# A change to a kernel

A Trainium2 kernel in raw Bass. Each change is traced through the code before it is run; then its result is given, and at the end why.

## The inputs

From the reference program:

~~~python
D_MODEL = 2048
BATCH = 1
SEQ = 512
DEPTH = 1
HEAD_DIM = 128
DN_HEADS = 6
DIL_HEADS = 4
NSA_HEADS = 6
DN_WIDTH = DN_HEADS * HEAD_DIM
DIL_WIDTH = DIL_HEADS * HEAD_DIM
NSA_WIDTH = NSA_HEADS * HEAD_DIM
MIX_WIDTH = DN_WIDTH + DIL_WIDTH + NSA_WIDTH
DN_CONV = 4
DN_CHUNK = 64
DT_MIN = 1e-3
DT_MAX = 1e-1
DIL_PATTERNS = ((128, 1), (512, 4), (2048, 16))
NSA_KV_GROUPS = 2
NSA_Q_PER_KV = NSA_HEADS // NSA_KV_GROUPS
CMP_LEN = 32
CMP_STRIDE = 16
CMP_HIDDEN = 256
SLC_BLOCK = 64
SLC_TOPK = 16
SLC_LOCAL = 2
SLC_Q_BLOCK = 32
WIN = 512
NSA_KV_COLS = 3 * 2 * NSA_KV_GROUPS * HEAD_DIM
NSA_GATE_COLS = 3 * NSA_HEADS
IN_COLS = 3 * DN_WIDTH + DN_WIDTH + 2 * DN_HEADS + 3 * DIL_WIDTH + NSA_WIDTH + NSA_KV_COLS + NSA_GATE_COLS
REL_BUCKETS = 32
REL_MAX_DIST = 2048
N_BIAS_HEADS = DIL_HEADS + NSA_HEADS
D_FF = 5632
FFN_CONV = 3
Q_BLOCK = 128
EPS = 1e-6
NEG = -1e30
kernel_name = 'hybrid_deltanet_dilated_nsa_convffn'
_drawn_inputs = setup_inputs
def setup_inputs(seed: int = 0) -> dict:
    key = jax.random.key(seed)
    ks = jax.random.split(key, 17)
    f32 = jnp.float32
    L = DEPTH
    def nrm(k, shape, scale):
        return jax.random.normal(k, shape, f32) * scale
    dt = jnp.exp(jax.random.uniform(ks[5], (L, DN_HEADS), f32, minval=math.log(DT_MIN), maxval=math.log(DT_MAX)))
    return {
        'x': nrm(ks[0], (BATCH, SEQ, D_MODEL), 1.0),
        'norm1_g': 1.0 + nrm(ks[1], (L, D_MODEL), 0.02),
        'w_in': nrm(ks[2], (L, D_MODEL, IN_COLS), D_MODEL ** -0.5),
        'dn_conv': nrm(ks[3], (L, DN_CONV, 3 * DN_WIDTH), DN_CONV ** -0.5),
        'dn_a_log': jnp.log(jax.random.uniform(ks[4], (L, DN_HEADS), f32, minval=1.0, maxval=16.0)),
        'dn_dt_bias': dt + jnp.log(-jnp.expm1(-dt)),
        'dn_norm_g': 1.0 + nrm(ks[6], (L, HEAD_DIM), 0.02),
        'cmp_pos': nrm(ks[7], (L, 2, CMP_LEN, HEAD_DIM), 0.02),
        'cmp_w1': nrm(ks[8], (L, 2, CMP_LEN * HEAD_DIM, CMP_HIDDEN), (CMP_LEN * HEAD_DIM) ** -0.5),
        'cmp_w2': nrm(ks[9], (L, 2, CMP_HIDDEN, HEAD_DIM), CMP_HIDDEN ** -0.5),
        'w_out': nrm(ks[10], (L, MIX_WIDTH, D_MODEL), MIX_WIDTH ** -0.5),
        'norm2_g': 1.0 + nrm(ks[11], (L, D_MODEL), 0.02),
        'ffn_up': nrm(ks[12], (L, D_MODEL, 2 * D_FF), D_MODEL ** -0.5),
        'ffn_conv': nrm(ks[13], (L, FFN_CONV, 2 * D_FF), FFN_CONV ** -0.5),
        'ffn_down': nrm(ks[14], (L, D_FF, D_MODEL), D_FF ** -0.5),
        'rel_bias': nrm(ks[15], (N_BIAS_HEADS, REL_BUCKETS), 0.2),
        'final_g': 1.0 + nrm(ks[16], (D_MODEL,), 0.02),
    }
def setup_inputs(seed=0):
    import zlib
    import numpy as np
    out = dict(_drawn_inputs(seed))
    spreads = {}
    factors = {'norm1_g': 4.112,
     'dn_norm_g': 7.334,
     'cmp_pos': 64.0,
     'norm2_g': 12.345,
     'final_g': 8.441,
     'rel_bias': 4.345}
    for name, (base, spread) in spreads.items():
        noise = np.random.default_rng([zlib.crc32(name.encode()), seed]).standard_normal(out[name].shape)
        drawn = base * np.exp(spread * noise) if base else spread * noise
        out[name] = jnp.asarray(drawn.astype(out[name].dtype))
    for name, factor in factors.items():
        out[name] = (out[name] * factor).astype(out[name].dtype)
    return out
~~~

## The kernel

This version passes the check below. Parts that the changes do not touch are left out, as marked.

~~~python
import math
from contextlib import ExitStack, contextmanager
from itertools import islice
import numpy as np
import concourse.bass as bass
from concourse import mybir
F32 = mybir.dt.float32
F32R = mybir.dt.float32r
ALU = mybir.AluOpType
ACT = mybir.ActivationFunctionType
AX = mybir.AxisListType
P = 128
SEQ = 512
D_MODEL = 2048
HD = 128
TB = SEQ // P
KT = D_MODEL // P
DN_H, DIL_H, NSA_H, NSA_G = 6, 4, 6, 2
NSA_R = NSA_H // NSA_G
CHUNK = 128
N_CHUNK = SEQ // CHUNK
D_FF = 5632
FT = D_FF // P
GT = 4
N_GROUP = FT // GT
CMP_LEN, CMP_STRIDE, CMP_HID = 32, 16, 256
N_CMP = (SEQ - CMP_LEN) // CMP_STRIDE + 1
BUCKETS, REL_MAX = 32, 2048
EPS = 1e-6
SCALE = HD ** -0.5
BIG = 1e30
FILL_NORM, FILL_A, FILL_AT, FILL_Y, FILL_D, FILL_UW, FILL_C = 10, 2, 3, 2, 2, 3, 2
# ... lines 33 to 36 left out
YLEN = 1024
FFN_UNIT = 4 * DN_H + 3 * DIL_H + 6 * NSA_G + 2 * 4 + NSA_H + KT
C_G, C_BETA, C_GC, C_BG, C_KD = range(5)
LEVELS = (2, 4, 8, 16, 32, 64)
(K_ID, K_ONE, K_TRI, K_ML, K_MU, K_M1, K_M1T) = range(7)
# ... lines 42 to 48 stand in the diff
        self.n, self.reg, self.per = 0, None, 0
    def at(self, k=0, div=1, scale=1):
        v = scale * ((self.n + k) // div)
# ... lines 52 to 58 left out
def repeat(engine, times, *counts):
    with engine.Fori(0, times) as i:
        for c, per, _ in counts:
# ... lines 62 to 67 left out
def program(nc, t):
    with ExitStack() as ctx:
        def sem(name):
            return ctx.enter_context(nc.semaphore(name))
        def sb(c, name, shape, dt=F32):
            return c.enter_context(nc.sbuf_tensor(name, shape, dt))
        h_hi = sb(ctx, "h_hi", [P, KT, SEQ], F32R)
        h_lo = sb(ctx, "h_lo", [P, KT, SEQ], F32R)
# ... lines 76 to 82 left out
        eps_t = sb(ctx, "eps_t", [P, 1])
        one_t = sb(ctx, "one_t", [P, 1])
        bank = [ctx.enter_context(nc.psum_tensor(f"bank{i}", [P, QW], F32)) for i in range(8)]
        PB, W = bank[:4], bank[4:]
        ident, ones = cst[:, K_ID, :], cst[:, K_ONE, :]
        ob = [sb(ctx, f"head_out{g}", [P, SEQ]) for g in range(NSA_G)]
        mix_d = nc.dram_tensor("mix_scratch", (KT, P, SEQ), F32).ap()
        row_d = nc.dram_tensor("bias_row", (DIL_H + NSA_H, YLEN), F32)
        rows_d = nc.dram_tensor("bias_rows", (DIL_H + NSA_H, P, YLEN), F32)
# ... lines 92 to 98 left out
        def load_unit(sp):
            if sp_u.n >= 2:
                sp.wait_ge(lo_done, sp_u.at(-1, scale=4))
            u = sp_u.at()
            s = sp_u.n % 2
            src = t["weights"][u, :, :] if sp_u.reg is None else t["weights"][bass.ds(u, 1), :, :]
            if sp_u.reg is not None:
                src = src.rearrange("u p n -> p (u n)")
            sp.dma_start(raw_of(sp_u.n)[:, s, :], src).then_inc(raw_in[s], 16)
            sp_u.n += 1
# ... lines 109 to 140 left out
        def step(ins):
            ins.then_inc(dve_chain, 1)
            dve_c.n += 1
        def settle(dve):
            dve.wait_ge(dve_chain, dve_c.at())
        def link(dve, ins):
            step(ins)
            settle(dve)
# ... lines 149 to 156 left out
        def project(pe, pb, kt, tiles=None):
# ... lines 158 to 168 left out
        def filler(pe, units, before=None, first=0):
            steps = iter([(u, kt) for u in range(first, units) for kt in range(KT)])
            def fill(n):
                for u, kt in islice(steps, n):
                    if kt == 0 and before is not None:
                        before(u)
                    project(pe, u, kt)
# ... lines 176 to 183 left out
        def spread_bias(sp, heads):
            sp.wait_ge(stored, STORED2)
            for h in heads:
                src = bass.AP(tensor=row_d, offset=h * YLEN, ap=[[0, P], [1, YLEN]])
                sp.dma_start(rows_d.ap()[h, :, :], src).then_inc(rows_in, 16)
        def load_table(sp, tab, heads, width):
            sp.wait_ge(rows_in, 16 * (DIL_H + NSA_H))
            for i, h in enumerate(heads):
                src = bass.AP(tensor=rows_d, offset=h * P * YLEN + P - 1, ap=[[YLEN - 1, P], [1, width]])
                sp.dma_start(tab[:, i, :], src).then_inc(table_in, 16)
# ... lines 194 to 200 left out
        with ExitStack() as c1, nc.Block() as block:
# ... lines 202 to 208 left out
            def _(sp):
# ... lines 210 to 230 left out
            def _(pool):
                nc.gpsimd.memset(eps_t[:], EPS).then_inc(const_ready, 1)
                nc.gpsimd.memset(one_t[:], 1.0).then_inc(const_ready, 1)
            @block.scalar
            def _(act):
# ... lines 236 to 254 left out
            def _(dve):
# ... lines 256 to 273 left out
            def _(pe):
# ... lines 275 to 284 left out
        with ExitStack() as c2, nc.Block() as block:
            names = ("gb qp kp vp zs qT kT kbg kdec vb m1 D DT EG qg A AT T U Y attnT u wT vn sk osc cr").split()
            B = {n: sb(c2, f"dn_{n}", [P, SEQ]) for n in names}
            LT = sb(c2, "dn_LT", [P, len(LEVELS), SEQ])
# ... lines 289 to 296 left out
            st, sk = sb(c2, "small_t", [N_SMALL, SEQ]), sb(c2, "small_tok", [P, TB, N_SMALL])
# ... lines 298 to 308 left out
            (g_rep, grow_ps, conv_v, z_free, silu_a, sqr_a, norm_ps, root_a, qk_n, tr_ps, tr_used, masks_v, decay_a,
             kk_ps, qk_ps, a_v, at_ps, at_a, lt_g, t_v, u_v, y_ps, y_a, d_ps, uw_ps, uw_a, ready_v, v_ps, vn_v,
             s_ps, s_v, o_a, osc_v, o_ps, o_v) = (
                sem(f"dn_{n}") for n in (
                    "g_rep grow_ps conv_v z_free silu_a sqr_a norm_ps root_a qk_n tr_ps tr_used masks_v decay_a "
# ... lines 314 to 319 stand in the diff
                for kt in range(KT):
                    for n, (a, b) in enumerate(((sw_hi, h_hi), (sw_lo, h_hi), (sw_hi, h_lo))):
                        m = nc.tensor.matmul(W[0][0:N_SMALL, :], a[:, kt, :], b[:, kt, :],
# ... lines 323 to 336 left out
            def rms_act(act):
                act.wait_ge(ss_ps, 1)
                nc.scalar.activation(r_row[:], W[3][:], ACT.Sqrt, bias=eps_t[:], scale=1.0 / D_MODEL).then_inc(r_root, 1)
            def rms_dve(dve):
                dve.wait_ge(r_root, 1)
                nc.vector.reciprocal(r_row[:], r_row[:]).then_inc(r_ok, 1)
# ... lines 343 to 359 left out
            def small_act(act):
# ... lines 361 to 371 left out
                nc.scalar.activation(ax[:], ax[:], ACT.Ln, bias=one_t[:]).then_inc(g_a, 1)
# ... lines 373 to 376 left out
            def small_dve(dve):
# ... lines 378 to 382 left out
                nc.vector.tensor_tensor(sk[:], W[1][:, 0:TB * 32].rearrange("p (b c) -> p b c", b=TB)[:, :, 0:N_SMALL],
                                        bc(r_col[:], N_SMALL), ALU.mult).then_inc(sm_tok, 1)
# ... lines 385 to 388 left out
                link(dve, nc.vector.tensor_scalar(eb[:], eb[:], 1.0, None, ALU.add))
                step(nc.vector.reciprocal(tok[:, :, C_BETA, :], eb[:]))
                link(dve, nc.vector.tensor_scalar(gate[:], gate[:], 1.0, None, ALU.add))
                step(nc.vector.reciprocal(gate[:], gate[:]))
                link(dve, nc.vector.scalar_tensor_tensor(gr[:], xa[:], 0.0, ax[:], ALU.max, ALU.add))
                link(dve, nc.vector.scalar_tensor_tensor(gr[:], gr[:], -1.0, bc(ab[:, 0, :], TB), ALU.mult, ALU.mult))
# ... lines 395 to 397 left out
                link(dve, nc.vector.tensor_copy(tok[:, :, C_GC, :], W[2][:, 0:DN_H * TB].rearrange("p (h b) -> p h b", h=DN_H)))
# ... lines 399 to 401 left out
                link(dve, nc.vector.tensor_tensor(tok[:, :, C_BG, :], tok[:, :, C_BG, :], tok[:, :, C_BETA, :], ALU.mult))
            def dn_pe(pe, h, next_units, first=False, last=False):
# ... lines 404 to 410 left out
                fill = filler(pe, next_units, bank_read)
                pe.wait_ge(g_rep, h + 1)
                for b in range(TB):
                    m = nc.tensor.matmul(W[0][:, b * P:(b + 1) * P], B["gb"][:, b * P:(b + 1) * P],
                                         cst[:, K_TRI, :], start=True, stop=True)
                m.then_inc(grow_ps, 1)
# ... lines 417 to 424 stand in the diff
                    pe.wait_ge(osc_v, h)
                    turn_out(pe, PB[2])
                for b in range(TB):
# ... lines 428 to 448 stand in the diff
                    m = nc.tensor.transpose(W[0][:, b * P:(b + 1) * P], B["A"][:, b * P:(b + 1) * P], ident)
                m.then_inc(at_ps, 1)
                fill(FILL_AT)
                for lv in range(NL):
                    pe.wait_ge(lt_g, NL * h + lv + 1)
                    pe.wait_ge(t_v, NL * h + lv + 1)
                    if lv == 0:
                        pe.wait_ge(tr_used, 2 * h + 2)
                    for b in range(TB):
                        c = slice(b * P, (b + 1) * P)
                        m = nc.tensor.matmul(W[1][:, c], LT[:, lv, c], B["T"][:, c], start=True, stop=True)
                    m.then_inc(y_ps, 1)
                    fill(FILL_Y)
# ... lines 462 to 468 stand in the diff
                            m = nc.tensor.matmul(W[2][:, c], B["U"][:, c], B["Y"][:, c], start=True, stop=True)
                        m.then_inc(d_ps, 1)
                    for b in range(TB):
# ... lines 472 to 477 stand in the diff
                    c = slice(b * P, (b + 1) * P)
                    m = nc.tensor.matmul(W[2][:, c], B["kbg"][:, c], B["U"][:, c], start=True, stop=True)
                m.then_inc(uw_ps, 1)
                for b in range(TB):
                    c = slice(b * P, (b + 1) * P)
                    m = nc.tensor.matmul(W[1][:, c], B["U"][:, c], B["vb"][:, c], start=True, stop=True)
                m.then_inc(uw_ps, 1)
                fill(FILL_UW)
                for c in range(N_CHUNK):
                    cc = slice(c * CHUNK, (c + 1) * CHUNK)
                    if c == 0:
                        pe.wait_ge(uw_a, 2 * h + 2)
                        pe.wait_ge(ready_v, 2 * h + 2)
# ... lines 491 to 493 left out
                    nc.tensor.matmul(W[3][:, cc], B["qg"][:, cc], S[:], start=True, stop=False)
                    fill(FILL_C)
# ... lines 496 to 498 left out
                    nc.tensor.matmul(W[3][:, cc], B["attnT"][:, cc], B["vn"][:, cc],
                                     start=False, stop=True).then_inc(s_ps, 1)
                    fill(FILL_C)
                fill(1000)
                if last:
# ... lines 504 to 509 left out
            def silu_part(act, h):
                for i, n in enumerate(("qp", "kp", "vp")):
# ... lines 512 to 514 left out
                    if i < 2:
                        nc.scalar.activation(B[("Y", "sk")[i]][:], B[n][:], ACT.Square).then_inc(sqr_a, 1)
# ... lines 517 to 520 left out
            def conv_steps(dve, h):
                step(nc.vector.tensor_copy(hg[:], of_head(tok, h)[:, C_G, :]))
                link(dve, nc.vector.tensor_copy(cw[:], of_head(cwa, h)))
                nc.vector.tensor_copy(v3(B["gb"][:]), bc(hg[:], P)).then_inc(g_rep, 1)
                yield
                for i, n in enumerate(("qp", "kp", "vp")):
# ... lines 527 to 529 left out
                    nc.vector.tensor_tensor(B["cr"][:], PB[i][:], r_row[:], ALU.mult).then_inc(raw_v, 1)
                    yield
                    dve.wait_ge(raw_v, 3 * h + i + 1)
                    step(nc.vector.tensor_scalar(B[n][:], B["cr"][:], cw[:, i, 3:4], None, ALU.mult))
                    yield
                    for k in (1, 2, 3):
                        settle(dve)
                        ins = nc.vector.scalar_tensor_tensor(
                            B[n][:, k:SEQ], B["cr"][:, 0:SEQ - k], cw[:, i, 3 - k:4 - k], B[n][:, k:SEQ],
                            ALU.mult, ALU.add)
                        if k < 3:
                            step(ins)
# ... lines 542 to 544 left out
            def dn_act(act, h, splits, last):
                left = [splits]
                def sp_hi(n):
# ... lines 548 to 556 stand in the diff
                nc.scalar.activation(B["D"][:], B["D"][:], ACT.Exp, scale=-1.0).then_inc(decay_a, 1)
                nc.scalar.activation(B["DT"][:], B["DT"][:], ACT.Exp).then_inc(decay_a, 1)
                sp_hi(2)
                act.wait_ge(at_ps, h + 1)
                nc.scalar.activation(B["AT"][:], W[0][:], ACT.Copy).then_inc(at_a, 1)
                act.wait_ge(z_free, h + 1)
                nc.scalar.activation(B["zs"][:], B["zs"][:], ACT.Silu).then_inc(zs_a, 1)
                sp_hi(2)
                for lv in range(NL):
                    act.wait_ge(y_ps, NL * h + lv + 1)
                    nc.scalar.activation(B["Y"][:], W[1][:], ACT.Copy).then_inc(y_a, 1)
                    sp_hi(1)
                for i, n in enumerate(("wT", "u")):
                    act.wait_ge(uw_ps, 2 * h + i + 1)
                    nc.scalar.activation(B[n][:], W[2 - i][:], ACT.Copy).then_inc(uw_a, 1)
                sp_hi(16)
                if not last:
                    silu_part(act, h + 1)
                act.wait_ge(s_ps, 2 * N_CHUNK * (h + 1))
                for b in range(TB):
                    alink(act, nc.scalar.activation(trash[:], W[3][:, b * P:(b + 1) * P], ACT.Square,
# ... lines 578 to 583 stand in the diff
                dve.wait_ge(zs_a, h + 1)
                nc.vector.scalar_tensor_tensor(ob[0][:], src[:], ng[:], B["zs"][:], ALU.mult, ALU.mult)\
                    .then_inc(o_v, 1)
                dve.wait_ge(o_v, h + 2)
            def dn_dve(dve, h, splits, last, first=False):
                left = [min(splits, EARLY)]
                def sp_lo(n):
                    n = min(n, left[0])
# ... lines 592 to 602 stand in the diff
                link(dve, nc.vector.tensor_tensor(v3(B["m1"][:]), v3(W[0][:]), bc(hp[:, C_GC, :], P), ALU.subtract))
                step(nc.vector.tensor_tensor(v3(B["D"][:]), v3(B["m1"][:]), c3b(K_ML), ALU.add))
                nc.vector.tensor_tensor(v3(B["DT"][:]), v3(B["m1"][:]), c3b(K_MU), ALU.add).then_inc(masks_v, 1)
                dve.wait_ge(tr_ps, 2 * h + 1)
                nc.vector.tensor_tensor(v3(B["vb"][:]), v3(W[3][:]), bc(hp[:, C_BETA, :], P), ALU.mult)\
# ... lines 608 to 614 stand in the diff
                dve.wait_ge(a_v, h + 1)
                link(dve, nc.vector.tensor_tensor(v3(B["T"][:]), v3(B["A"][:]), c3b(K_M1), ALU.mult))
                nc.vector.tensor_tensor(v3(B["T"][:]), c3b(K_ID), v3(B["T"][:]), ALU.subtract).then_inc(t_v, 1)
                dve.wait_ge(q_used, 16 * h + 16)
                nc.vector.tensor_tensor(B["zs"][:], PB[3][:], r_row[:], ALU.mult).then_inc(z_free, 1)
                dve.wait_ge(tr_ps, 2 * h + 2)
                step(nc.vector.tensor_tensor(v3(B["kbg"][:]), v3(W[1][:]), bc(hp[:, C_BG, :], P), ALU.mult))
                nc.vector.tensor_tensor(v3(B["kdec"][:]), v3(W[1][:]), bc(hp[:, C_KD, :], P), ALU.mult)\
                    .then_inc(tr_used, 1)
                sp_lo(1)
# ... lines 625 to 633 stand in the diff
                        dve.wait_ge(d_ps, (2 * NL - 1) * h + 2 * lv + 1)
                        dve.wait_ge(u_v, (NL + 1) * h + lv + 1)
                        nc.vector.tensor_tensor(B["T"][:], B["T"][:], W[2][:], ALU.subtract).then_inc(t_v, 1)
                        dve.wait_ge(d_ps, (2 * NL - 1) * h + 2 * lv + 2)
# ... lines 638 to 645 stand in the diff
                sp_lo(16)
                dve.wait_ge(uw_a, 2 * h + 2)
                for c in range(N_CHUNK):
                    cc = slice(c * CHUNK, (c + 1) * CHUNK)
# ... lines 650 to 655 left out
                    nc.vector.scalar_tensor_tensor(S[:], S[:], B["EG"][:, end:end + 1], W[2][:, 0:P],
                                                   ALU.mult, ALU.add).then_inc(s_v, 1)
                    for _ in range(4):
# ... lines 659 to 661 left out
                for _ in convs:
                    pass
                dve.wait_ge(o_a, h + 1)
                link(dve, nc.vector.reciprocal(rms[:], rms[:]))
                nc.vector.tensor_tensor(v3(B["osc"][:]), v3(W[3][:]), bc(rms[:], P), ALU.mult).then_inc(osc_v, 1)
                if last:
                    head_out(dve, h, W[1])
            def dn_pool(pool, h):
                for lv in range(NL):
                    pool.wait_ge(at_a, h + 1)
                    nc.gpsimd.tensor_tensor(v3(LT[:, lv, :]), v3(B["AT"][:]), c3b(K_LV + lv), ALU.mult)\
# ... lines 673 to 677 left out
            def _(sp):
# ... lines 679 to 694 left out
            def _(pool):
# ... lines 696 to 698 left out
            def _(pe):
                fill = filler(pe, 4, first=2)
# ... lines 701 to 714 left out
            def _(act):
# ... lines 716 to 727 left out
            def _(dve):
# ... lines 729 to 756 left out
        def attend_pe(pe, n, k, q, v, lg, PT, out, start, stop, fill, fills, after=None):
# ... lines 758 to 802 left out
        def attend_act(act, n, lg, nm, den, PT, first, split):
# ... lines 804 to 810 left out
            for b in range(TB):
                act.wait_ge(att_m, 4 * n + b + 1)
                nc.scalar.activation(lg[:, b, 0:(b + 1) * P], lg[:, b, 0:(b + 1) * P], ACT.Exp,
                                     bias=nm[:, b:b + 1], accum_out=den[:, b:b + 1]).then_inc(att_e, 1)
# ... lines 815 to 820 left out
        with ExitStack() as c3, nc.Block() as block:
# ... lines 822 to 828 left out
            def dil_pe(pe, n):
                fill = filler(pe, 3)
# ... lines 831 to 842 left out
            def dil_act(act, n):
# ... lines 844 to 848 left out
            def dil_dve(dve, n, hd):
                settle(dve)
                dve.wait_ge(q_used, Q3 + 12 * n)
                nc.vector.scalar_tensor_tensor(qs[:], PB[0][:], SCALE, r_row[:], ALU.mult, ALU.mult).then_inc(q_ev, 1)
                nc.vector.tensor_tensor(ks[:], PB[1][:], r_row[:], ALU.mult).then_inc(k_ev, 1)
# ... lines 854 to 858 left out
                def bias(a, e):
# ... lines 860 to 869 left out
            def _(sp):
# ... lines 871 to 876 left out
            def _(pe):
# ... lines 878 to 881 left out
            def _(act):
# ... lines 883 to 886 left out
            def _(dve):
# ... lines 888 to 895 left out
        m_hi, m_lo = sem("mix_hi"), sem("mix_lo")
        MIX_EARLY = [*range(DN_H + DIL_H)] + [DN_H + DIL_H + NSA_R * g + r for r in range(NSA_R - 1) for g in range(NSA_G)]
        MIX_LATE = [DN_H + DIL_H + NSA_R * g + NSA_R - 1 for g in range(NSA_G)]
        MIX_ORDER = MIX_EARLY + MIX_LATE
# ... lines 900 to 905 left out
        WO_PAIR = [(u, kt) for q in range(4) for u in range(2) for kt in range(4 * q, 4 * q + 4)]
        def mix_hi(act, i):
# ... lines 908 to 914 left out
        def mix_lo(dve, i):
            kt = MIX_ORDER[i]
            dve.wait_ge(m_hi, i + 1)
            nc.vector.tensor_tensor(h_lo[:, kt, :], mix_src(i), h_hi[:, kt, :].bitcast(F32), ALU.subtract)\
                .then_inc(m_lo, 1)
        with ExitStack() as c4, nc.Block() as block:
# ... lines 921 to 923 left out
            kT = [[sb(c4, f"nsa_k{br}{g}", [P, SEQ]) for g in range(NSA_G)] for br in range(2)]
# ... lines 925 to 934 left out
            lc, pt_mid = sb(c4, "cmp_lg", [P, NSA_G, TB, N_CMP]), sb(c4, "cmp_PT", [NC2, NSA_G, SEQ])
# ... lines 936 to 948 left out
            def evicted(engine, u):
                if u in V_UNITS:
                    engine.wait_ge(v_ev, V_UNITS.index(u) + 1)
                else:
                    engine.wait_ge(kx_ev, K_UNITS.index(u) + 1)
            Q_CMP = Q4 + 4 * (UNITS - 3)
# ... lines 955 to 963 stand in the diff
                        project(pe, u, kt)
                return fill
            def nsa_pe(pe, r, last):
                fill = wo_filler(pe) if last else filler(pe, 2)
                pe.wait_ge(q_ev, 2 * r + 2)
# ... lines 969 to 976 left out
                def step_scores(t):
                    g, br = group(t // TB)
                    scores(n0 + t // TB, t % TB, qs[g], kT[br][g])
                def values(i):
                    g, br = group(i)
                    pe.wait_ge(att_pt, 4 * (n0 + i) + TB)
                    for sb_ in range(TB):
                        m = nc.tensor.matmul(PB[2 + g][:, sb_ * P:SEQ], vt[br][g][:, sb_, :], PT[:, sb_, sb_ * P:SEQ],
# ... lines 985 to 989 left out
                fill(0 if last else 8)
# ... lines 991 to 1016 left out
            def mix_step(split, engine):
                if mixed[split] < len(MIX_EARLY):
                    split(engine, mixed[split])
                    mixed[split] += 1
            def nsa_act(act, r, last):
                left = [4 if last else 8]
                def sp_hi(k):
                    k = min(k, left[0])
                    left[0] -= k
                    split_hi(act, k)
                for g in range(NSA_G):
                    for b in range(TB):
                        act.wait_ge(c_m, 2 * r + g + 1)
                        ins = nc.scalar.activation(lc[:, g, b, :], lc[:, g, b, :], ACT.Exp, bias=nmc[:, g, b:b + 1],
# ... lines 1031 to 1036 left out
                def exps(t):
                    b = t % TB
                    act.wait_ge(att_m, 4 * n0 + t + 1)
                    nc.scalar.activation(lg[:, b, 0:(b + 1) * P], lg[:, b, 0:(b + 1) * P], ACT.Exp,
                                         bias=nm[:, b:b + 1], accum_out=den[:, b:b + 1]).then_inc(att_e, 1)
# ... lines 1042 to 1050 left out
                if not last:
                    sp_hi(1)
                for g in range(NSA_G):
# ... lines 1054 to 1074 stand in the diff
                    dve.wait_ge(q_used, Q_HEAD + 8 * r - 4 * (1 - g))
                    nc.vector.scalar_tensor_tensor(qs[g][:], PB[g][:], SCALE, r_row[:], ALU.mult, ALU.mult).then_inc(q_ev, 1)
                    c0 = 3 * (NSA_R * g + r)
                    src = gate[:, c0:c0 + 3, :] if isinstance(c0, int) else gate[:, bass.ds(c0, 3), :]
                    step(nc.vector.tensor_copy(gs[:, 3 * g:3 * g + 3, :], src))
                settle(dve)
            def nsa_dve(dve, r, last):
                left = [4 if last else 8]
# ... lines 1083 to 1086 left out
                def bias_of(g):
                    hd = NSA_R * g + r
                    def bias(a, e, s=1):
# ... lines 1090 to 1092 left out
                    return bias
                for g in range(NSA_G):
                    dve.wait_ge(c_s, 2 * r + g + 1)
                    for b in range(TB):
                        a = TW_DIL - P - P * b + CMP_LEN - 1
                        ins = nc.vector.tensor_tensor(lc[:, g, b, :], W[g][:, b * N_CMP:(b + 1) * N_CMP],
                                                      bias_of(g)(a, a + CMP_STRIDE * (N_CMP - 1) + 1, CMP_STRIDE), ALU.add)
                        step(ins)
                    settle(dve)
                    link(dve, nc.vector.tensor_reduce(nmc[:, g, :], lc[:, g], AX.X, ALU.max, negate=True))
# ... lines 1103 to 1113 left out
                if not last:
                    sp_lo(1)
                for g in range(NSA_G):
                    dve.wait_ge(c_e, 2 * r + g + 1)
                    link(dve, nc.vector.tensor_scalar(denc[:, g, :], denc[:, g, :], 1e-30, None, ALU.max))
                    link(dve, nc.vector.reciprocal(denc[:, g, :], denc[:, g, :]))
                    link(dve, nc.vector.tensor_tensor(denc[:, g, :], denc[:, g, :], gs[:, 3 * g, :], ALU.mult))
                    nc.vector.tensor_tensor(lc[:, g], lc[:, g], bc(denc[:, g, :], N_CMP), ALU.mult).then_inc(c_p, 1)
                for t in range(STEPS):
# ... lines 1123 to 1136 stand in the diff
                    dve.wait_ge(att_p, 4 * (N4 + 4 * (r + 1)))
                    take_q(dve, r + 1)
                dve.wait_ge(stored, 16 * (DN_H + DIL_H) + STORED2 + 32 * r)
# ... lines 1140 to 1144 left out
            def _(sp):
# ... lines 1146 to 1150 left out
                for r in range(NSA_R):
                    load_units(sp, (Q_HEAD + 8 * min(r + 1, NSA_R - 1) + AHEAD + 3) // 4 + (r == NSA_R - 1))
                    if r == NSA_R - 1:
                        sp.wait_ge(q_used, Q_HEAD + 8 * r)
                        sp.wait_ge(stored, 16 * (DN_H + DIL_H + NSA_G * r) + STORED2)
                        load_mix(sp, range(0, DN_H + DIL_H), m_in[0])
# ... lines 1157 to 1162 stand in the diff
            @block.tensor
            def _(pe):
                def turn_v(i):
# ... lines 1166 to 1169 left out
                for u in range(3, UNITS):
# ... lines 1171 to 1174 left out
                    if u - 1 in V_UNITS:
                        turn_v(V_UNITS.index(u - 1))
                for i in range(2):
                    pe.wait_ge(cb_l, i + 1)
                    evicted(pe, UNITS - 2 + i)
                    for q in range(W1Q):
                        s = pe_q.n % RING
                        pe.wait_ge(lo_done, pe_q.at(1))
                        for ll in range(2):
                            l = 2 * q + ll
                            for n, (a, b) in enumerate(((cb_hi[i], w_hi), (cb_lo[i], w_hi), (cb_hi[i], w_lo))):
# ... lines 1186 to 1192 left out
                fill = filler(pe, 2)
# ... lines 1194 to 1223 left out
            def _(act):
                for u in range(UNITS):
                    if u in V_UNITS:
                        act.wait_ge(q_used, Q4 - 12 + 4 * (u + 1))
                        if u in V_UNITS[2:]:
                            act.wait_ge(kv_tr, V_UNITS.index(u) - 1)
# ... lines 1230 to 1245 left out
            def _(dve):
                dve.wait_ge(par4, 32)
                def take_v(i):
                    dve.wait_ge(kv_tr, i + 1)
                    nc.vector.tensor_tensor(vt[i // 2][i % 2][:], W[i][:].rearrange("p (b n) -> p b n", b=TB),
                                            bc(r_col[:], P), ALU.mult).then_inc(kv_vt, 1)
                def blocks(i):
                    for g in range(NSA_G):
                        for a in range(2):
                            src = lg[:, 2 * i + g, CMP_STRIDE * a:CMP_STRIDE * (a + N_CMP)]\
                                .rearrange("p (c l) -> p c l", l=CMP_STRIDE)
                            dst = cb[:, CMP_STRIDE * a:CMP_STRIDE * (a + 1), g * N_CMP:(g + 1) * N_CMP]\
                                .rearrange("p l c -> p c l")
                            pp = pos[:, i, None, CMP_STRIDE * a:CMP_STRIDE * (a + 1)].to_broadcast([P, N_CMP, CMP_STRIDE])
                            ins = nc.vector.tensor_tensor(dst, src, pp, ALU.add)
# ... lines 1261 to 1268 left out
                for u in range(UNITS):
                    if u in K_UNITS:
                        dve.wait_ge(q_used, Q4 - 12 + 4 * (u + 1))
                        nc.vector.tensor_tensor(KV_DST[u], PB[u % 4][:], r_row[:], ALU.mult).then_inc(kx_ev, 1)
# ... lines 1273 to 1316 left out
        def h2_low(dve, d):
            dve.wait_ge(h2_a, d + 1)
            nc.vector.scalar_tensor_tensor(h2[d][1], x1[:, d, :], g2[:, d:d + 1], h2[d][0].bitcast(F32),
                                           ALU.mult, ALU.subtract).then_inc(h2_v, 1)
# ... lines 1321 to 1331 left out
        with nc.Block() as block:
            @block.sync
            def _(sp):
                for c in range(CG):
                    sp.dma_start(x1[:, 4 * c:4 * c + 4, :], t["x_t"][:, 4 * c:4 * c + 4, :]).then_inc(xr_in, 16)
                sp.dma_start(g2[:], t["g2"]).then_inc(g2_in, 16)
                sp.dma_start(fg[:], t["final_g"]).then_inc(g2_in, 16)
                load_units(sp, FFN_UNIT)
# ... lines 1340 to 1346 stand in the diff
                    pe.wait_ge(wo_free, d + 1)
                    for kt in range(KT):
                        project(pe, d % 4, kt)
            @block.scalar
            def _(act):
                for i in range(len(MIX_EARLY), KT):
                    mix_hi(act, i)
# ... lines 1354 to 1363 left out
            def _(dve):
                dve.sem_inc(wo_free, 4)
                for i in range(len(MIX_EARLY), KT):
                    mix_lo(dve, i)
                dve.wait_ge(m_lo, KT)
# ... lines 1369 to 1381 left out
        with ExitStack() as c7, nc.Block() as block:
# ... lines 1383 to 1393 left out
            def up_pe(pe, g, first=False):
                for j in range(GT):
                    for v in range(2):
# ... lines 1397 to 1402 left out
                        if first and j == 0 and v == 0:
                            pe.wait_ge(ss_v, KT + 1)
                            nc.tensor.matmul(W[0][:], ones, ssq[:], start=True, stop=True).then_inc(r2_ps, 1)
# ... lines 1406 to 1422 left out
            def up_act(act, g, q_start, first=False):
                for j in range(GT):
                    split_hi(act, 8)
                    for v, dst in ((0, cg), (1, cv)):
# ... lines 1427 to 1435 left out
                        nc.scalar.activation(dst, us[v], ACT.Copy, scale=fwg[:, v, 2, j:j + 1]).then_inc(tap_a, 1)
# ... lines 1437 to 1440 left out
            def up_dve(dve, g, q_start, first=False):
                g4 = g * GT
                for v in range(2):
                    for k in range(3):
                        src = fw[:, v, k, g4:g4 + GT] if isinstance(g, int) else \
# ... lines 1446 to 1452 left out
                for j in range(GT):
                    split_lo(dve, 8)
                    for v, dst in ((0, cg), (1, cv)):
                        if first and j == 0 and v == 0:
                            dve.wait_ge(r2_root, 1)
                            nc.vector.reciprocal(r2[:], r2[:]).then_inc(r2_ok, 1)
                            dve.wait_ge(r2_ok, 1)
                        dve.wait_ge(q_used, q_start + 8 * j + 4 * v + 4)
                        nc.vector.tensor_tensor(us[v], PB[2 * (j % 2) + v][:], r2[:], ALU.mult).then_inc(up_free, 1)
# ... lines 1462 to 1465 left out
                        nc.vector.scalar_tensor_tensor(dst[:, 2:SEQ], us[v][:, 0:SEQ - 2], fwg[:, v, 0, j:j + 1],
                                                       dst[:, 2:SEQ], ALU.mult, ALU.add).then_inc(conv_v7, 1)
# ... lines 1468 to 1470 left out
                    nc.vector.tensor_tensor(gf, cg, cv, ALU.mult).then_inc(prod_v, 1)
# ... lines 1472 to 1474 left out
            def down_dve(dve, g, q_start, last=False):
                for c in range(CG):
                    if not (last and c == CG - 1):
                        split_lo(dve, 4)
                    for b in range(4):
# ... lines 1480 to 1484 left out
                        dst = x1[:, 4 * c + b, :]
                        nc.vector.tensor_tensor(dst, dst, W[b][:], ALU.add).then_inc(dn_free, 1)
# ... lines 1487 to 1496 left out
            def _(sp):
# ... lines 1498 to 1504 left out
            def _(pe):
# ... lines 1506 to 1512 left out
                nc.tensor.matmul(W[0][:], ones, ssq[:], start=True, stop=True).then_inc(fin_ps, 1)
            UPQ, DNQ = 8 * GT, 4 * CG
            @block.scalar
            def _(act):
# ... lines 1517 to 1533 left out
                nc.scalar.activation(r2[:], W[0][:], ACT.Sqrt, bias=eps_t[:], scale=1.0 / D_MODEL).then_inc(fin_root, 1)
            @block.vector
            def _(dve):
# ... lines 1537 to 1553 left out
                nc.vector.reciprocal(r2[:], r2[:]).then_inc(fin_ok, 1)
# ... lines 1555 to 1600 left out
        for part in range(4):
            columns(w_in, part * dn_w + h * HD)
    for h in range(DIL_H):
        for part in range(3):
# ... lines 1605 to 1669 left out
~~~

## The check

Each version is built for the chip and then run in the instruction-level simulator with its race detector on. The run must end, and the outputs must be finite and agree with the reference within bounds. A version can fail by a data race, a semaphore race, a deadlock, NaN or inf, wrong values, a read of memory that it has not written, or a refusal by the build. The simulator fills memory that was never written with NaN and refuses most reads of bytes that still belong to an earlier tile.

## Change 1, to the kernel above

~~~diff
--- before.py
+++ after.py
@@ -42,7 +42,7 @@
 K_LV = 7
 N_CST = K_LV + len(LEVELS)
 N_SMALL = 2 * DN_H + 3 * NSA_H
-TICKS = {"dn_dve": 21, "dn_act": 4, "dil_dve": 16, "nsa_dve": 50, "dil_act": 10, "nsa_act": 6,
+TICKS = {"dn_dve": 22, "dn_act": 4, "dil_dve": 16, "nsa_dve": 50, "dil_act": 10, "nsa_act": 6,
          "ffn_dve": 13, "ffn_act": 24}
 class Count:
     def __init__(self):
@@ -314,6 +314,7 @@
                     "kk_ps qk_ps a_v at_ps at_a lt_g t_v u_v y_ps y_a d_ps uw_ps uw_a ready_v v_ps vn_v "
                     "s_ps s_v o_a osc_v o_ps o_v").split())
             NL = len(LEVELS)
+            QK_LEVEL = 3
             EARLY = 14
             def small_pe(pe):
                 pe.wait_ge(sm_lo, 1)
@@ -417,8 +418,8 @@
                 pe.wait_ge(sqr_a, 2 * h + 2)
                 if not first:
                     pe.wait_ge(s_v, (N_CHUNK + 1) * h)
+                nc.tensor.matmul(W[2][:], ones, B["sk"][:], start=True, stop=True).then_inc(norm_ps, 1)
                 nc.tensor.matmul(W[1][:], ones, B["Y"][:], start=True, stop=True).then_inc(norm_ps, 1)
-                nc.tensor.matmul(W[2][:], ones, B["sk"][:], start=True, stop=True).then_inc(norm_ps, 1)
                 pe.wait_ge(silu_a, 3 * h + 3)
                 if not first:
                     fill(2)
@@ -428,21 +429,16 @@
                     m = nc.tensor.transpose(W[3][:, b * P:(b + 1) * P], B["vp"][:, b * P:(b + 1) * P], ident)
                 m.then_inc(tr_ps, 1)
                 fill(FILL_NORM if first else FILL_NORM - 2)
-                pe.wait_ge(qk_n, 2 * h + 2)
+                pe.wait_ge(qk_n, 2 * h + 1)
                 for b in range(TB):
                     m = nc.tensor.matmul(W[2][:, b * P:(b + 1) * P], B["kT"][:, b * P:(b + 1) * P],
                                          B["kT"][:, b * P:(b + 1) * P], start=True, stop=True)
                 m.then_inc(kk_ps, 1)
+                pe.wait_ge(root_a, 2 * h + 2)
                 for b in range(TB):
                     m = nc.tensor.transpose(W[1][:, b * P:(b + 1) * P], B["kT"][:, b * P:(b + 1) * P], ident)
                 m.then_inc(tr_ps, 1)
-                fill(2)
-                pe.wait_ge(tr_used, 2 * h + 1)
-                for b in range(TB):
-                    m = nc.tensor.matmul(W[3][:, b * P:(b + 1) * P], B["kT"][:, b * P:(b + 1) * P],
-                                         B["qT"][:, b * P:(b + 1) * P], start=True, stop=True)
-                m.then_inc(qk_ps, 1)
-                fill(FILL_A)
+                fill(2 + FILL_A)
                 pe.wait_ge(a_v, h + 1)
                 pe.wait_ge(decay_a, 3 * h + 1)
                 for b in range(TB):
@@ -462,7 +458,7 @@
                     pe.wait_ge(y_a, NL * h + lv + 1)
                     pe.wait_ge(u_v, (NL + 1) * h + lv + 1)
                     if lv == 0:
-                        pe.wait_ge(ready_v, 2 * h + 1)
+                        pe.wait_ge(tr_used, 2 * h + 1)
                     if lv < NL - 1:
                         for b in range(TB):
                             c = slice(b * P, (b + 1) * P)
@@ -472,6 +468,13 @@
                         c = slice(b * P, (b + 1) * P)
                         m = nc.tensor.matmul(W[3][:, c], B["Y"][:, c], B["U"][:, c], start=True, stop=True)
                     m.then_inc(d_ps, 1)
+                    if lv == QK_LEVEL + 1:
+                        pe.wait_ge(qk_n, 2 * h + 2)
+                        pe.wait_ge(at_a, h + 1)
+                        for b in range(TB):
+                            m = nc.tensor.matmul(W[0][:, b * P:(b + 1) * P], B["kT"][:, b * P:(b + 1) * P],
+                                                 B["qT"][:, b * P:(b + 1) * P], start=True, stop=True)
+                        m.then_inc(qk_ps, 1)
                     fill(FILL_D)
                 pe.wait_ge(u_v, (NL + 1) * h + NL + 1)
                 for b in range(TB):
@@ -548,9 +551,9 @@
                     n = min(n, left[0])
                     left[0] -= n
                     split_hi(act, n)
-                for i, n in enumerate(("A", "AT")):
+                for i, n in enumerate(("AT", "qg")):
                     act.wait_ge(norm_ps, 2 * h + i + 1)
-                    nc.scalar.activation(B[n][:], W[1 + i][:], ACT.Sqrt, bias=eps_t[:]).then_inc(root_a, 1)
+                    nc.scalar.activation(B[n][:], W[2 - i][:], ACT.Sqrt, bias=eps_t[:]).then_inc(root_a, 1)
                 sp_hi(2)
                 act.wait_ge(masks_v, h + 1)
                 nc.scalar.activation(B["EG"][:], W[0][:], ACT.Exp).then_inc(decay_a, 1)
@@ -578,6 +581,15 @@
                                                     accum_out=ssq[:, b:b + 1]))
                 nc.scalar.activation(rms[:], ssq[:], ACT.Sqrt, bias=eps_t[:], scale=1.0 / HD).then_inc(o_a, 1)
                 act.wait_ge(o_a, h + 1)
+            def scale_q(dve, h, part):
+                if part < 2:
+                    half = slice(part * SEQ // 2, (part + 1) * SEQ // 2)
+                    dve.wait_ge(root_a, 2 * h + 2)
+                    step(nc.vector.reciprocal(B["qg"][:, half], B["qg"][:, half]))
+                else:
+                    settle(dve)
+                    nc.vector.scalar_tensor_tensor(B["qT"][:], B["qp"][:], SCALE, B["qg"][:], ALU.mult, ALU.mult)\
+                        .then_inc(qk_n, 1)
             def head_out(dve, h, src):
                 dve.wait_ge(stored, 16 * h + STORED2)
                 dve.wait_ge(o_ps, h + 1)
@@ -592,11 +604,9 @@
                     left[0] -= n
                     split_lo(dve, n)
                 link(dve, nc.vector.tensor_copy(hp[:], of_head(tok, h)))
-                for i, (r, src, dst, sc) in enumerate((("A", "qp", "qT", SCALE), ("AT", "kp", "kT", 1.0))):
-                    dve.wait_ge(root_a, 2 * h + i + 1)
-                    link(dve, nc.vector.reciprocal(B[r][:], B[r][:]))
-                    nc.vector.scalar_tensor_tensor(B[dst][:], B[src][:], sc, B[r][:], ALU.mult, ALU.mult)\
-                        .then_inc(qk_n, 1)
+                dve.wait_ge(root_a, 2 * h + 1)
+                link(dve, nc.vector.reciprocal(B["AT"][:], B["AT"][:]))
+                nc.vector.tensor_tensor(B["kT"][:], B["kp"][:], B["AT"][:], ALU.mult).then_inc(qk_n, 1)
                 if not first:
                     head_out(dve, h - 1, PB[2])
                 dve.wait_ge(grow_ps, h + 1)
@@ -608,7 +618,7 @@
                     .then_inc(tr_used, 1)
                 dve.wait_ge(kk_ps, h + 1)
                 dve.wait_ge(decay_a, 3 * h + 2)
-                dve.wait_ge(qk_n, 2 * h + 2)
+                dve.wait_ge(qk_n, 2 * h + 1)
                 link(dve, nc.vector.tensor_tensor(B["A"][:], W[2][:], B["D"][:], ALU.mult))
                 nc.vector.tensor_tensor(v3(B["A"][:]), v3(B["A"][:]), bc(hp[:, C_BETA, :], P), ALU.mult)\
                     .then_inc(a_v, 1)
@@ -625,9 +635,6 @@
                 dve.wait_ge(at_a, h + 1)
                 link(dve, nc.vector.tensor_tensor(v3(B["U"][:]), v3(B["AT"][:]), c3b(K_M1T), ALU.mult))
                 nc.vector.tensor_tensor(v3(B["U"][:]), c3b(K_ID), v3(B["U"][:]), ALU.subtract).then_inc(u_v, 1)
-                dve.wait_ge(decay_a, 3 * h + 3)
-                dve.wait_ge(qk_ps, h + 1)
-                nc.vector.tensor_tensor(B["attnT"][:], W[3][:], B["DT"][:], ALU.mult).then_inc(ready_v, 1)
                 sp_lo(3)
                 for lv in range(NL):
                     if lv < NL - 1:
@@ -638,8 +645,14 @@
                     else:
                         dve.wait_ge(d_ps, (2 * NL - 1) * (h + 1))
                     nc.vector.tensor_tensor(B["U"][:], B["U"][:], W[3][:], ALU.subtract).then_inc(u_v, 1)
+                    if lv < QK_LEVEL:
+                        scale_q(dve, h, lv)
                     sp_lo(2 if lv < 3 else 1)
+                dve.wait_ge(decay_a, 3 * h + 3)
+                dve.wait_ge(qk_ps, h + 1)
+                nc.vector.tensor_tensor(B["attnT"][:], W[0][:], B["DT"][:], ALU.mult).then_inc(ready_v, 1)
                 nc.vector.memset(S[:], 0.0).then_inc(s_v, 1)
+                dve.wait_ge(qk_n, 2 * h + 2)
                 nc.vector.tensor_tensor(B["qg"][:], B["qT"][:], B["EG"][:], ALU.mult).then_inc(ready_v, 1)
                 convs = iter(()) if last else conv_steps(dve, h + 1)
                 next(convs, None)
@@ -955,9 +968,12 @@
             Q_HEAD = Q_CMP + 2 * W1Q + 8
             STEPS = 4 * TB
             NSA_FILLS = (1, 2) * (STEPS // 2)
-            WO_FILLS = (0,) * 7 + (2,) * 9
+            WO_FILLS = (0,) * 5 + (1,) + (2,) * 10
+            WO_EARLY = WO_PAIR[:3 * len(WO_PAIR) // 4]
+            MIX_AT = 3
+            WO_SPLIT_AT = (8, 10, 12, 14)
             def wo_filler(pe):
-                steps = iter(WO_PAIR[:len(WO_PAIR) // 2])
+                steps = iter(WO_EARLY)
                 def fill(n):
                     for u, kt in islice(steps, n):
                         pe.wait_ge(m_lo, kt + 1)
@@ -1054,21 +1070,16 @@
                     act.wait_ge(c_t, 2 * r + g + 1)
                     nc.scalar.activation(PTc[:, g, :], W[2 + g][0:N_CMP, :], ACT.Copy).then_inc(c_pt, 1)
                 for t in range(STEPS):
+                    if last and t >= MIX_AT:
+                        mix_step(mix_hi, act)
+                    if t in WO_SPLIT_AT if last else t % 2:
+                        sp_hi(1)
                     if t:
                         exps(t)
                         turned(t - 1)
-                    if last and t >= TB:
-                        mix_step(mix_hi, act)
-                    if not last and t % 2:
-                        sp_hi(1)
+                if last:
+                    mix_step(mix_hi, act)
                 turned(STEPS - 1)
-                if last:
-                    for _ in range(TB):
-                        mix_step(mix_hi, act)
-                sp_hi(8)
-                if last:
-                    for _ in range(TB):
-                        mix_step(mix_hi, act)
                 sp_hi(8)
             def take_q(dve, r):
                 for g in range(NSA_G):
@@ -1123,14 +1134,13 @@
                     if t:
                         rows(t)
                         norm(t - 1)
-                    if last and t >= TB:
+                    if last and t >= MIX_AT:
                         mix_step(mix_lo, dve)
-                    if not last and t % 2:
+                    if t in WO_SPLIT_AT if last else t % 2:
                         sp_lo(1)
                 norm(STEPS - 1)
                 if last:
-                    for _ in range(TB):
-                        mix_step(mix_lo, dve)
+                    mix_step(mix_lo, dve)
                     sp_lo(8)
                 else:
                     sp_lo(8)
@@ -1157,6 +1167,7 @@
                         for g in range(NSA_G):
                             a = DN_H + DIL_H + NSA_R * g
                             load_mix(sp, range(a, a + NSA_R - 1), m_in[1])
+                        load_unit(sp)
                     for g in range(NSA_G if r < NSA_R - 1 else 0):
                         sp.wait_ge(o_v4, 2 * r + g + 1)
                         sp.dma_start(mix_d[DN_H + DIL_H + NSA_R * g + r, :, :], ob[g][:]).then_inc(stored, 16)
@@ -1340,7 +1351,7 @@
                 load_unit(sp)
             @block.tensor
             def _(pe):
-                for u, kt in WO_PAIR[len(WO_PAIR) // 2:]:
+                for u, kt in WO_PAIR[len(WO_EARLY):]:
                     pe.wait_ge(m_lo, len(MIX_EARLY) if kt < MIX_LATE[0] else KT)
                     project(pe, u, kt)
                 for d in range(2, KT):
~~~

### Trace

1. Hunks in order.
 - `TICKS["dn_dve"]` goes from 21 to 22. `QK_LEVEL = 3` is added.
 - Norm matmuls swap: `sk`→`W[2]` first, `Y`→`W[1]` second (`norm_ps`).
 - kk waits `qk_n` 2h+1. The k transposes into `W[1]` wait `root_a` 2h+2. The qk matmul leaves `W[3]`. Fills merge.
 - Level 0 waits `tr_used` 2h+1 instead of `ready_v`.
 - qk is put at `lv == 4`, into `W[0]`.
 - ScalarE roots go to `AT` (from `W[2]`) and `qg` (from `W[1]`).
 - New `scale_q`; DVE head start scales k only; `attnT` moves after the levels and reads `W[0]`.
 - NSA: `WO_FILLS`, `WO_EARLY` (24 pairs instead of 16), `MIX_AT`, `WO_SPLIT_AT`; the ScalarE and DVE mix steps move; one more `load_unit`; the later block starts at `WO_PAIR[24:]`.

2. Ticks. Removed: two `link` reciprocals (2 steps). Added: one `link` and two `step` halves from `scale_q` parts 0 and 1 (3 steps). Part 2 only settles. Net +1, so 22 agrees with the constant.

3. Roots. ScalarE i=0 waits `norm_ps` 2h+1 and reads `W[2]`; i=1 waits 2h+2 and reads `W[1]`. The matmul order matches: `sk` (k) then `Y` (q). Is anyone still reading old `AT` or `qg`? The norm matmuls follow `s_v` (N_CHUNK+1)h and all of head h-1's PE reads of `qg` in program order. The Trainium skill's TensorE page says matmuls complete in program order. Old `AT` readers finished before head h-1's levels could. Both are covered.

4. k path. DVE waits `root_a` 2h+1, inverts `AT`, writes `kT`, and signals `qk_n` 2h+1. PE's kk into `W[2]` follows that, so ScalarE's read of `W[2]` is over. The transposes into `W[1]` wait `root_a` 2h+2, which is ScalarE's read of `W[1]`. Later ScalarE overwrites `AT` after `at_ps`, which follows `a_v`, which follows the `kT` write on DVE. Ordered.

5. `W[3]` at level 0. The removed wait covered DVE's read of qk from `W[3]`. The remaining reader is the `vb` multiply, which increments `tr_used` to 2h+1, and that is awaited. `W[1]` still has its `tr_used` 2h+2 wait.

6. qk at level 4. It waits `qk_n` 2h+2, which part 2 of `scale_q` gives in the DVE's lv=2 trip, after needing only `d_ps` of levels 0 to 2. PE issued those before level 4, so no cycle arises. `at_a` h+1 frees `W[0]` from ScalarE. DVE reads `W[0]` for `attnT` after `qk_ps`. The next head's `grow` matmul into `W[0]` comes after PE has waited `ready_v` 2h+2, and both increments are needed for that value. Closed.

7. `scale_q` itself: slices 0:256 and 256:512 of `qg`; both wait `root_a`; part 2 settles first, then writes `qT`. The final `qg` write waits `qk_n` 2h+2. Is `qp` overwritten too soon? The next head's `conv_steps` starts below that wait. Operands are SBUF tensors with one constant; nothing is illegal for VectorE.

8. NSA pair order. `WO_PAIR` runs q, then u, then four kt. `WO_EARLY` holds 24 pairs: indices 0–7 kt 0–3, 8–15 kt 4–7, 16–19 kt 8–11 for u=0, 20–23 kt 8–11 for u=1. Each does `pe.wait_ge(m_lo, kt + 1)` and then `project(pe, u, kt)`.

9. Does `m_lo >= kt + 1` mean row kt is split? `mix_lo` uses `kt = MIX_ORDER[i]`. `MIX_EARLY` is 0..9, then for r=0, g=0,1: 10, 13; for r=1: 11, 14. So the order is 0,1,…,9,10,13,11,14. For kt ≤ 10 the index equals kt and the wait suffices. For kt = 11 the index is 12, so its `h_lo[:, 11, :]` is signalled by `m_lo` = 13. The filler waits only for 12, which the split of row 13 (i=11) already gives. The earlier 16-pair list stopped at kt=7 and never reached this.

10. Could another wait order it? DVE runs mix step i = t-3 for t = 3..15, so i=11 falls at t=14 and i=12 (row 11) at t=15, after `rows(15)` and `norm(14)`; i=13 comes after `norm(15)`. `WO_FILLS` sums to 1 through trip 5, 3 through 6, 19 through 14 and 21 through 15. If the fills are taken one entry per step, pair index 19 (u=0, kt 11) falls in trip 15. A PE wait there on `rows(15)` or `norm(14)` would precede mix i=12 on DVE and would not cover it. The body of the PE step loop is left out, so a wait on `norm(15)` before that fill cannot be excluded from the print.

11. Weight splits as an order? `sp_lo(1)` at t = 8, 10, 12, 14 uses up `left = [4 …]`, so the last `sp_lo(8)` does nothing. Every `lo_done` of this round precedes mix i=12, and gives no order. On ScalarE, `mix_hi` for i=12 precedes `exps(15)`, so h_hi may be ordered by a later wait, but `mix_lo` runs on DVE and reads `h_hi` after `m_hi`.

12. The consequence: PE reads `h_lo[:, 11, :]` as a moving operand while DVE's `tensor_tensor` into the same bytes is ordered by nothing printed. The bytes hold an older value of `h_lo`, so a losing read would give finite stale data, but the race detector meets the unordered pair first.

13. Mix counts: 13 trips plus one after the loop is 14 on both engines, equal to `len(MIX_EARLY)`. The later block takes `WO_PAIR[24:]`, kt 12–15, waiting 14 for kt below `MIX_LATE[0]` = 12 and KT otherwise; all take KT. Good.

14. The added `load_unit(sp)` waits `lo_done` for the unit two back. Splits continue by four pieces in the last round, so no stall follows from the printed lines. The values of `AHEAD` and `RING` are left out.

15. Weighing. The DeltaNet reorganisation closes at each wait. The out-projection filler assumes that row kt is the (kt+1)th split, which fails for row 11. That missing order is the only fault found, and the forecast is a data race on `h_lo` row 11 between VectorE's write and TensorE's read. The remaining doubt is the omitted PE loop.

Verdict before the run: it fails with a data race (chance of passing: 9 in 100).

### Result

The version failed with a data race.

~~~text
RaceCondition: Single-core race (core 0)
READ(h_hi) without proper synchronization with prior op WRITE(h_hi) which is Activation instruction #617, but this READ is only synchronized with Activation instructions through #615.
Prior Instruction I-6201 : ACT Activation wait:S[mix_in1]>=32 out=[dt.float32r@h_hi_set+5632:[[8192, 128], [1, 512]]] in=[dt.float32@h_lo_set+5632:[[8192, 128], [1, 512]], 0, 1, 0] func=ActivationFunctionType.Copy  update:S[mix_hi]++1
Current Instruction I-5612 :  PE Matmult wait:S[mix_lo]>=12 out=[dt.float32@bank0_set:[[512, 128], [1, 512]]] in=[dt.float32r@h_hi_set+5632:[[8192, 128], [1, 512]], dt.float32r@w_hi_set+2432:[[4096, 128], [1, 128]]] start_tensor_calc=False stop_tensor_calc=False tile_size=(128, 128) tile_position=(0, 0) 
~~~

## Trying a fix

Step 9 found it; the message shows its `h_hi` side. Offset 5632 is row 11, `mix_lo` >= 12 the short wait, and Activation #617 the unordered write. The repair must split row 11 twelfth; reordering `MIX_EARLY` does so without lengthening any wait on TensorE.

~~~diff
--- before.py
+++ after.py
@@ -908,5 +908,5 @@
         m_in = [sem(f"mix_in{i}") for i in range(2)]
         m_hi, m_lo = sem("mix_hi"), sem("mix_lo")
-        MIX_EARLY = [*range(DN_H + DIL_H)] + [DN_H + DIL_H + NSA_R * g + r for r in range(NSA_R - 1) for g in range(NSA_G)]
+        MIX_EARLY = [*range(DN_H + DIL_H)] + [DN_H + DIL_H + NSA_R * g + r for g in range(NSA_G) for r in range(NSA_R - 1)]
         MIX_LATE = [DN_H + DIL_H + NSA_R * g + NSA_R - 1 for g in range(NSA_G)]
         MIX_ORDER = MIX_EARLY + MIX_LATE
~~~

The tail becomes 10, 11, 13, 14, so every row the filler uses, up to 11, is split number `kt + 1`, and `mix_lo` >= 12 covers row 11 on both engines. Counts stay at 14 and no wait grows, so no new cycle arises. Left-out lines that depend on the old order are a risk: likely they index `MIX_ORDER` and wait for both loads, as the printed `mix_in1` >= 32 suggests. A second fault hidden behind this one also remains possible. Chance of passing: 85 in 100.

The patched version passed the check.

The run confirms that row 11, split twelfth, satisfies `kt + 1`; it was not run on a chip. The patch cures the fault without a longer wait, and only row 13's split comes later, by one position. "The repair must split row 11 twelfth" is false: a wait of 13 in the old order would also cover it. The forecast guessed at left-out users of the order, so only the run speaks for those lines. In the new order `kt + 1` is too small for kt 12 alone, which is split fifteenth; the filler stops at kt 11 and does not reach it.

## Why change 1 failed

`m_lo` counts splits in `MIX_ORDER`, so a wait on it must reach at least the row's place there, counted from 1; `kt + 1` need not reach it. The old list of 16 pairs ended at kt 7, where the two agree.

Each `mix_lo` waits for `m_hi` of its own position first, so a sufficient `m_lo` covers both halves.

A run on a chip could give wrong values: the Trainium skill's overview says engines run in parallel and synchronise only through semaphores, so the matmul can take stale `h_hi`.

The trace in hindsight. The forecast of a data race was right, and steps 8, 9 and 10 decided it: their pair indices, positions and trips recount correctly.

Step 12 says that "the race detector meets the unordered pair first", meaning the `h_lo` pair, and step 15 repeats it with "data race on `h_lo` row 11 between VectorE's write and TensorE's read". The reported pair is ScalarE's write and PE's read of `h_hi`. The wait of 12 does not cover VectorE's later write of `h_lo` row 11 either, so that much of the two steps stands. Step 12's "older value of `h_lo`" is the loaded mix data, by the message, in which ScalarE takes its input from that row.

Step 11's "h_hi may be ordered by a later wait" was left open, and the message settles it: no wait orders that read. Step 10's doubt about the left-out PE loop is settled: nothing there ordered the read. Step 14 rested partly on constants left out.

To carry over. When a change extends a consumer's list over rows that a producer finishes in a permuted order, recompute each wait from the row's position in that order, and check every buffer that the semaphore stands for.
